# A change to a kernel

A Trainium2 kernel in Tile. Each change is traced through the code before it is run; then its result is given, and at the end why.

## The inputs

From the reference program:

~~~python
D_MODEL = 1024
BATCH = 1
SEQ = 1024
DEPTH = 1
HG_HEADS = 8
HG_DK = 128
HG_DV = D_MODEL // HG_HEADS
HG_KW = HG_HEADS * HG_DK
HG_VW = HG_HEADS * HG_DV
HG_CHUNK = 64
NSA_HEADS = 16
NSA_KV_HEADS = 4
NSA_GROUP = NSA_HEADS // NSA_KV_HEADS
NSA_DIM = 64
NSA_QW = NSA_HEADS * NSA_DIM
NSA_KVW = NSA_KV_HEADS * NSA_DIM
CMP_LEN = 32
CMP_STRIDE = 16
CMP_HIDDEN = 256
SEL_BLOCK = 64
SEL_TOPN = 8
SEL_FORCE = 1000.0
WINDOW = 512
NSA_Q_BLOCK = 32
ROPE_THETA = 10000.0
D_FF = ((8 * D_MODEL + 3 * 256 - 1) // (3 * 256)) * 256
DN_ALPHA = (2.0 * DEPTH) ** 0.25
DN_BETA = (8.0 * DEPTH) ** -0.25
LN_EPS = 1e-5
RMS_EPS = 1e-6
IN_SIZES = (HG_KW, HG_KW, HG_VW, HG_VW,
            NSA_QW, NSA_KVW, NSA_KVW, NSA_KVW, NSA_KVW, NSA_KVW, NSA_KVW,
            3 * NSA_HEADS, D_MODEL, D_MODEL)
IN_SPLITS = tuple(int(v) for v in np.cumsum(IN_SIZES)[:-1])
N_IN = int(sum(IN_SIZES))
kernel_name = 'hybrid_hgrn2_nsa_deepnorm_block'
_first_inputs = setup_inputs
~~~

The reference program's inputs, by name, type and shape:

~~~text
x: float32 [1, 1024, 1024]
positions: int32 [1, 1024]
w_in: float32 [1, 1024, 8752]
hg_lb_logits: float32 [2, 1024]
hg_norm_g: float32 [1, 128]
cmp_k_pos: float32 [1, 32, 64]
cmp_k_w1: float32 [1, 2048, 256]
cmp_k_b1: float32 [1, 256]
cmp_k_w2: float32 [1, 256, 64]
cmp_k_b2: float32 [1, 64]
cmp_v_pos: float32 [1, 32, 64]
cmp_v_w1: float32 [1, 2048, 256]
cmp_v_b1: float32 [1, 256]
cmp_v_w2: float32 [1, 256, 64]
cmp_v_b2: float32 [1, 64]
w_up_hg: float32 [1, 1024, 1024]
w_up_nsa: float32 [1, 1024, 1024]
w_o: float32 [1, 1024, 1024]
ln1_g: float32 [1, 1024]
ln1_b: float32 [1, 1024]
w_ffn_gate: float32 [1, 1024, 2816]
w_ffn_up: float32 [1, 1024, 2816]
w_ffn_down: float32 [1, 2816, 1024]
ln2_g: float32 [1, 1024]
ln2_b: float32 [1, 1024]
~~~

## The kernel

This version passes the check below. Parts that the changes do not touch are left out, as marked.

~~~python
import itertools
import math
from contextlib import ExitStack, nullcontext
import numpy as np
import concourse.bass as bass
import concourse.tile as tile
from concourse import mybir
F32 = mybir.dt.float32
F32R = mybir.dt.float32r
I32 = mybir.dt.int32
AF = mybir.ActivationFunctionType
OP = mybir.AluOpType
AX = mybir.AxisListType
S = 1024
D = 1024
KT = D // 128
ST = S // 128
KV = 4
G = 4
HD = 64
HH = 8
FF = 2816
FT = FF // 128
ALPHA = 2.0 ** 0.25
# ... lines 25 to 28 left out
TWO_PI = 2.0 * math.pi
# ... lines 30 to 64 left out
OFF = dict(zip(
    ["hq", "hf", "hi", "hg", "nq", "kc", "vc", "ks", "vs", "kw", "vw", "ng", "ga", "gb"],
    np.cumsum([0, 1024, 1024, 1024, 1024, 1024, 256, 256, 256, 256, 256, 256, 48, 1024])))
def column_order():
    r = rope_columns(256)
    pairs, names = [], []
    def add(name, idx):
        for n, c in enumerate(np.asarray(idx).reshape(-1, 256)):
            pairs.append(c)
            names.append((name, n))
    add("vc", OFF["vc"] + np.arange(256))
    add("kc", OFF["kc"] + r)
    add("ks", OFF["ks"] + r)
# ... lines 78 to 83 left out
    return np.concatenate(pairs), {k: n for n, k in enumerate(names)}, singles
PAIR_COLS, PAIRS, SINGLE_COLS = column_order()
SINGLES = {n: 8 * j for j, n in enumerate(("hq", "hf", "hg", "ga", "gb"))}
def body(tc, xT, xS, pos, csa, csb, wA, wB, wG, lbl, normg, kpos, kw1, kb1, kw2, kb2, vpos, vw1, vb1,
         vw2, vb2, wuh, wun, wo, ln1, wfg, wfu, wfd, ln2, out, dbg=None):
    nc = tc.nc
    ctx = ExitStack()
    dbg = dbg or {}
    def copy(eng, o, i):
        if eng == "act":
            nc.scalar.copy(o, i)
        elif eng == "dve":
            nc.vector.tensor_copy(o, i)
        else:
            nc.gpsimd.tensor_copy(o, i)
    def sub(eng, o, a, b):
        e = nc.vector if eng == "dve" else nc.gpsimd
        e.tensor_tensor(o, a, b, op=OP.subtract)
    def split(hi, lo, src, e1="act", e2="dve"):
        copy(e1, hi, src)
        sub(e2, lo, src, hi.bitcast(F32))
    def dma(o, i):
        o, i = (t.bitcast(F32) if t.dtype == F32R else t for t in (o, i))
        nc.sync.dma_start(o, i)
    def dmo(o, i):
        o, i = (t.bitcast(F32) if t.dtype == F32R else t for t in (o, i))
        nc.sync.dma_start(o, i)
    def mm3(ps, ah, al, bh, bl, start, stop):
        nc.tensor.matmul(ps, ah, bh, start=start, stop=False)
        nc.tensor.matmul(ps, ah, bl, start=False, stop=False)
        nc.tensor.matmul(ps, al, bh, start=False, stop=stop)
    with ctx:
        const = ctx.enter_context(tc.tile_pool(name="const", bufs=1))
        dram = ctx.enter_context(tc.tile_pool(name="dram", bufs=1, space=bass.MemoryType.DRAM))
        ca = const.tile([128, A_N], F32, name="ca")
        ident = ca[:, A_ID:A_ID + 128]
        powc = const.tile([128, 1], F32, name="powc")
        nc.vector.memset(powc, -0.5)
        Qd = dram.tile([KV, 4, 128, S], F32, name="Qd")
        Kd = dram.tile([2, 4, 128, S], F32, name="Kd")
        Vd = dram.tile([8, 128, ST, 128], F32, name="Vd")
        Rd = dram.tile([2, 2, 128, 2, 512], F32, name="Rd")
        Id = dram.tile([HH, 128, ST, 128], F32, name="Id")
        Gd = dram.tile([2, 8, 128, S], F32, name="Gd")
        Md = dram.tile([8, 128, S], F32, name="Md")
# ... lines 129 to 134 stand in the diff
        KC = kc_.tile([128, 2, KV * 64], F32R, name="KC")
        VC = kc_.tile([128, KV, 128], F32R, name="VC")
        px = ExitStack()
        xp = px.enter_context(tc.tile_pool(name="xp", bufs=1, side="right"))
        xh = xp.tile([128, KT, S], F32R, name="xh")
        xl = xp.tile([128, KT, S], F32R, name="xl")
        def chunk(pool, src, n, e1="act", e2="dve", raw=2):
            w = pool.tile([128, KT, n], F32, name="w", bufs=raw)
            dma(w, src)
            h = pool.tile([128, KT, n], F32R, name="wh")
            l = pool.tile([128, KT, n], F32R, name="wl")
            split(h, l, w, e1, e2)
            return h, l
        def proj_T(ps, w, half, c0=0):
            h, l = w
            sl = slice(half * 512, half * 512 + 512)
            cc = slice(c0, c0 + 128)
            for k in range(KT):
                mm3(ps, h[:, k, cc], l[:, k, cc], xh[:, k, sl], xl[:, k, sl], k == 0, k == KT - 1)
        def pair(name, i=0):
            return chunk(wpa, wA[PAIRS[name, i]], 256)
        def token_rows(pool, name, w, s2):
            h, l = w
            p = pool.tile([128, 2, 256], F32, name=name)
            for j in range(2):
                sl = slice((s2 + j) * 128, (s2 + j) * 128 + 128)
                for k in range(KT):
                    mm3(p[:, j], xh[:, k, sl], xl[:, k, sl], h[:, k], l[:, k], k == 0, k == KT - 1)
            return p
        p0 = ExitStack()
        pw = ExitStack()
        with p0:
            wpa = pw.enter_context(tc.tile_pool(name="wpa", bufs=2, side="right"))
            a0 = p0.enter_context(tc.tile_pool(name="a0", bufs=1))
            a2 = p0.enter_context(tc.tile_pool(name="a2", bufs=2))
            ps0 = p0.enter_context(tc.tile_pool(name="ps0", bufs=2, space=bass.MemoryType.PSUM))
            cosT = a0.tile([128, S], F32, name="cosT")
            sinT = a0.tile([128, S], F32, name="sinT")
            pt = a0.tile([128, S], I32, name="pt", tag="krt0")
            x0x = ExitStack()
            x0 = x0x.enter_context(tc.tile_pool(name="x0", bufs=1))
            src = wA[PAIRS["vc", 0]]
            w0 = [wpa.tile([128, KT, 256], d, name=n) for d, n in ((F32, "w"), (F32R, "wh"), (F32R, "wl"))]
            def piece(k, c):
                dma(w0[0][:, k, c], src[:, k, c])
                return lambda: split(w0[1][:, k, c], w0[2][:, k, c], w0[0][:, k, c])
            def rows(k, c=slice(0, S)):
                if k not in xr:
                    xr[k] = x0.tile([128, S], F32, name="xr", bufs=7)
                dma(xr[k][:, c], xT[:, k, c])
                return lambda: split(xh[:, k, c], xl[:, k, c], xr[k][:, c], "act", "dve")
            xr = {}
            first, second = slice(0, 128), slice(128, 256)
            todo = [piece(slice(0, 2), first), rows(0, slice(0, 512)), rows(0, slice(512, S)),
                    piece(slice(2, KT), first), rows(1), rows(2), piece(slice(0, KT), second)]
            nc.sync.dma_start(ca, csa)
            todo += [rows(k) for k in range(3, KT - 1)]
            for f in todo:
                f()
            rows(KT - 1)()
            w_first = w0[1:]
            dma(pt, pos.to_broadcast([128, S]))
            x0x.close()
            ang = a0.tile([128, S], F32, name="ang", tag="krt1")
            kk = a2.tile([128, S], F32, name="kk", tag="vt", bufs=1)
# ... lines 200 to 204 left out
            nc.vector.tensor_scalar(kk, kk, magic, None, op0=OP.subtract)
            rest = TWO_PI
            for bits in (8, 8, 8, 24):
                e = math.floor(math.log2(rest))
                q = 2.0 ** (e - bits + 1)
                cpart = math.floor(rest / q) * q if bits < 24 else float(np.float32(rest))
                rest -= cpart
# ... lines 212 to 215 left out
            nc.scalar.activation(kk, ang, AF.Sin, scale=0.5)
            nc.vector.tensor_tensor(kk, kk, kk, op=OP.mult)
            nc.vector.tensor_scalar(cosT, kk, -2.0, 1.0, op0=OP.mult, op1=OP.add)
            def rope(name, i, sink):
                w = pair(name, i)
                for half in range(2):
                    sl = slice(half * 512, half * 512 + 512)
                    pa = ps0.tile([128, 512], F32, name="pa", bufs=2)
                    pb = ps0.tile([128, 512], F32, name="pb", bufs=2)
                    proj_T(pa, w, half)
                    proj_T(pb, w, half, 128)
                    t = [a2.tile([128, 512], F32, name=f"rt{j}") for j in range(4)]
                    nc.vector.tensor_tensor(t[0], pa, cosT[:, sl], op=OP.mult)
                    nc.vector.tensor_tensor(t[3], pa, sinT[:, sl], op=OP.mult)
                    nc.vector.tensor_tensor(t[1], pb, sinT[:, sl], op=OP.mult)
                    nc.vector.tensor_tensor(t[2], pb, cosT[:, sl], op=OP.mult)
                    nc.gpsimd.tensor_tensor(t[0], t[0], t[1], op=OP.subtract)
                    nc.gpsimd.tensor_tensor(t[2], t[2], t[3], op=OP.add)
                    sink(half, t[0], t[2])
            def halves(y1, y2):
                r = [a2.tile([128, 512], F32R, name=f"rh{j}") for j in range(4)]
                split(r[0], r[2], y1)
                split(r[1], r[3], y2)
                return r
            def sink_q(kv):
                def f(half, y1, y2):
                    sl = slice(half * 512, half * 512 + 512)
                    for c, y in enumerate(halves(y1, y2)):
                        dmo(Qd[kv, c, :, sl], y)
                return f
            def sink_k(br):
                def f(half, y1, y2):
                    sl = slice(half * 512, half * 512 + 512)
                    for c, y in enumerate(halves(y1, y2)):
                        dmo(Kd[br, c, :, sl], y)
                return f
            krt = [a0.tile([128, 2, 8, 64], F32, name=f"krt{j}", tag=f"krt{j}") for j in range(2)]
            def to_blocks(dst, half, src, eng):
                o = dst[:, :, :, half * 32:half * 32 + 32].rearrange("p a r m -> p m r a")
                i = src.rearrange("p (m r a) -> p m r a", r=8, a=2)
                for a in range(2):
                    if eng == "act":
                        nc.scalar.copy(o[:, :, :, a], i[:, :, :, a])
# ... lines 259 to 263 left out
            def compress_relay(kind):
                for j in range(2):
                    dmo(Rd[kind, j], krt[j].rearrange("p a r m -> p a (r m)"))
            CM = [dict(posT=kpos, w1=kw1, b1=kb1, w2=kw2, b2=kb2), dict(posT=vpos, w1=vw1, b1=vb1, w2=vw2, b2=vb2)]
            def compress_begin(kind):
                C = CM[kind]
# ... lines 270 to 276 left out
            def compress_keys(kind):
                C = CM[kind]
# ... lines 279 to 291 left out
                split(kh[:, :, :, :64], kl[:, :, :, :64], k4)
                places = C["pt"].rearrange("p (a r) -> p r a", a=2)[:, :, None, :].to_broadcast([128, 8, 2, 2])
                for kv in range(KV):
                    h, l = (t[:, kv, :, 64:].rearrange("p r (t a) -> p r t a", a=2) for t in (kh, kl))
                    split(h, l, places)
                C["k"] = kh, kl
            def compress_hidden(kind, a):
                C = CM[kind]
                kh, kl = C["k"]
                wh, wl = chunk(wpa, C["w1"][:, 8 * a:8 * a + 8], 256)
                for r in range(8):
                    for j in range(2):
                        js = slice(j * 128, j * 128 + 128)
                        mm3(C["hps"][j], wh[:, r, js], wl[:, r, js],
                            kh[:, :, r, a:a + 66], kl[:, :, r, a:a + 66],
                            a == 0 and r == 0, a == 1 and r == 7)
            def compress_end(kind):
                C = CM[kind]
                w2s, b1s, hps = C["w2s"], C["b1s"], C["hps"]
                hid = a0.tile([128, 2, KV * 64], F32, name="hid")
                for j in range(2):
# ... lines 313 to 316 left out
                    nc.scalar.activation(sg, hid[:, j], AF.Tanh, scale=0.5)
                    nc.vector.tensor_scalar(sg, sg, 0.5, 0.5, op0=OP.mult, op1=OP.add)
                    nc.vector.tensor_tensor(hid[:, j], hid[:, j], sg, op=OP.mult)
                if kind == 0:
# ... lines 321 to 328 left out
                    split(KC[:, 0], KC[:, 1], kc)
                else:
# ... lines 331 to 340 left out
                    nc.scalar.copy(vf, pv)
                    split(VC[:64, :, :64], VC[:64, :, 64:], vf)
                    nc.scalar.copy(VC[64:], VC[:64])
            c0 = p0.enter_context(tc.tile_pool(name="c0", bufs=1))
            def values(name, i, evacuate):
                w = pair(name, i)
                for s2 in range(0, ST, 2):
                    evacuate(s2, token_rows(ps0, "pa" if s2 % 4 else "pb", w, s2))
            def sink_v(br):
                def f(s2, p):
                    vt = a2.tile([128, KV, 2, 128], F32R, name="vt", tag="vt", bufs=1)
                    p_ = p.rearrange("p t (c d) -> p c t d", d=64)
                    split(vt[:, :, :, :64], vt[:, :, :, 64:], p_)
                    dmo(Vd[4 * br:4 * br + 4, :, s2:s2 + 2].rearrange("c p t d -> p c (t d)"),
                        vt.rearrange("p c t d -> p c (t d)"))
                return f
            def gate_chunk():
                w = wpa.tile([128, KT, 128], F32, name="wg", tag="w")
                dma(w, wG)
                h = wpa.tile([128, KT, 128], F32R, name="wgh", tag="wh")
                l = wpa.tile([128, KT, 128], F32R, name="wgl", tag="wl")
                split(h, l, w)
                gT = a2.tile([48, S], F32, name="gT", tag="vt", bufs=1)
                for half in range(2):
                    p = ps0.tile([128, 512], F32, name="pa", bufs=2)
                    proj_T(p, (h, l), half)
                    nc.scalar.activation(gT[:, half * 512:half * 512 + 512], p[:48], AF.Tanh, scale=0.5)
                gp = ps0.tile([128, ST, 48], F32, name="pb", bufs=2)
                for st in range(ST):
                    nc.tensor.transpose(gp[:, st], gT[:, st * 128:st * 128 + 128], ident[:48, :48])
                nc.vector.tensor_scalar(gates, gp, 0.5, 0.5, op0=OP.mult, op1=OP.add)
            for half in range(2):
                for j, nm in ((0, "pa"), (1, "pb")):
                    pa = ps0.tile([128, 512], F32, name=nm, bufs=2)
                    proj_T(pa, w_first, half, 128 * j)
                    to_blocks(krt[j], half, pa, "act")
# ... lines 377 to 385 left out
            rope("ks", 0, sink_k(0))
# ... lines 387 to 405 left out
        t1 = p1.enter_context(tc.tile_pool(name="t1", bufs=1))
# ... lines 407 to 409 left out
        pss = p1.enter_context(tc.tile_pool(name="pss", bufs=2, space=bass.MemoryType.PSUM))
# ... lines 411 to 428 left out
        def begin_recurrence():
            h1 = H["h1"] = p1h.enter_context(tc.tile_pool(name="h1", bufs=1))
# ... lines 431 to 450 left out
            at = h1.tile([128, 4, 128], F32, name="at")
            nc.vector.memset(at, 0.0)
            H.update(lb1=lb1, lbm=lbm, ng=ng, hmi=hmi, at=at)
        def forget(h, T):
            h1 = H["h1"]
            W = single("hf", h)
# ... lines 457 to 478 left out
        def query(h, T):
            h1 = H["h1"]
            W = single("hq", h)
# ... lines 482 to 489 left out
        def output_gate(h, T):
            h1 = H["h1"]
            W = single("hg", h)
# ... lines 493 to 500 left out
        def states(h, half, T):
# ... lines 502 to 512 left out
            S_ = T["S", half] = [T["st"]]
# ... lines 514 to 533 left out
                    sn = h1.tile([128, 128], F32, name="st", bufs=9)
# ... lines 535 to 538 left out
        def outputs(h, half, T):
# ... lines 540 to 543 left out
            last = T["end"]
            for pr in range(4):
# ... lines 546 to 548 left out
                for e in range(2):
                    t = slice(pr * 128 + e * 64, pr * 128 + e * 64 + 64)
                    last = nc.tensor.matmul(pot[:, t], S_[2 * pr + e], qd[:, t], start=False, stop=e == 1)
# ... lines 552 to 561 left out
        def finish(h, T):
            for half in range(2):
                p = psp.tile([128, 512], F32, name="pj")
                for j in range(4):
                    nc.tensor.transpose(
                        p[:, j * 128:j * 128 + 128],
                        T["rs"][:, half * 4 + j:half * 4 + j + 1].to_broadcast([128, 128]), ident)
# ... lines 569 to 571 left out
                dmo(Ad[h, :, half * 512:half * 512 + 512], o)
        def begin_states(h, T):
            h1 = H["h1"]
            vi = T["vi"] = h1.tile([128, ST, 128], F32, name="vi")
            dma(vi, Id[h])
            T["st"] = h1.tile([128, 128], F32, name="st", bufs=9)
            nc.vector.memset(T["st"], 0.0)
            T["rs"] = h1.tile([128, 8], F32, name="rs", bufs=2)
        def recurrences():
            Ts = [{} for _ in range(HH)]
            later = {}
            def at(n, fn, *a):
                later.setdefault(n, []).append((fn, a))
# ... lines 585 to 593 left out
            for h in range(HH):
                T = Ts[h]
                for _ in itertools.chain(forget(h, T), query(h, T), mixing_gate(0, h), output_gate(h, T),
                                         mixing_gate(1, h)):
                    for fn, a in later.pop(n, ()):
                        with tc.high_priority(offset=800):
# ... lines 600 to 602 left out
            for n in sorted(later):
                for fn, a in later[n]:
                    with tc.high_priority(offset=800):
                        fn(*a)
        def mixing_gate(which, i):
            w = single("ga" if which == 0 else "gb", i)
            for half in range(2):
# ... lines 610 to 612 left out
                nc.scalar.activation(sg, p, AF.Tanh, scale=0.5)
                dmo(Gd[which, i, :, half * 512:half * 512 + 512], sg)
                yield
        def load_kv(kv):
            r = {}
            for br in range(2):
                t = t1.tile([128, 2, S + 64 * br], F32R, name=f"K{br}")
                for rep in range(2):
                    for j in range(2):
                        o = 64 * rep + 32 * j
                        dma(t[o:o + 32, :, :S], Kd[br, j::2, 32 * kv:32 * kv + 32].rearrange("c d s -> d c s"))
                r["k", br] = t
                t = t1.tile([128, ST, 128], F32R, name=f"V{br}")
                dma(t, Vd[br * 4 + kv])
                r["v", br] = t
            return r
        def unit(kv, qt, KV_):
            Q = t1.tile([128, G, 128], F32R, name="Q", bufs=2)
            for c in range(4):
                dma(Q[32 * c:32 * c + 32],
# ... lines 633 to 635 left out
            copy("pool", kw[:, :, 128 * qt + 128:128 * qt + 192], KC[:, :, kv * 64:kv * 64 + 64])
            pc = t1.tile([128, G, 64], F32, name="pc", bufs=2)
            sm = t1.tile([128, 8, G], F32, name="sm", bufs=2)
            bb = None
            def branch(br):
# ... lines 641 to 648 left out
                if br == 0 and bb is not None:
                    mb = t1.tile([128, 512], F32, name="mb")
                    b0 = (nk - wx) // 64
                    nc.gpsimd.tensor_tensor(
                        mb[:, :wx].rearrange("p (b s) -> p b s", s=64),
                        cs[:, C_CB + 512 - wx:C_CB + 512].rearrange("p (b s) -> p b s", s=64),
                        bb[:, b0:b0 + wx // 64, None].to_broadcast([128, wx // 64, 64]), op=OP.add)
                mx = t1.tile([128, G, 2], F32, name="mx", bufs=2)
                Pt = t1.tile([128, G, S if br == 0 else 640], F32, name=f"P{br}")
                den, c = sm[:, 2 + 2 * br], sm[:, 3 + 2 * br]
                for g in range(G):
                    P = Pt[:, g]
                    for pi in range(npc):
                        ps = pss.tile([128, 512], F32, name="sc")
                        ks = slice(k0 + pi * wx, k0 + pi * wx + wx)
                        for c_ in range(2):
                            nc.tensor.matmul(ps[:, :wx], Q[:, g], KV_["k", br][:, c_, ks],
                                             start=c_ == 0, stop=c_ == 1)
                        w = wx
                        if br == 1 and pi == npc - 1:
                            w -= 64
                            nc.vector.tensor_tensor(pc[:, g], ps[:, w:wx],
                                                    cs[:, C_CM + 56 - 8 * qt:C_CM + 120 - 8 * qt], op=OP.add)
                        po = P[:, pi * wx:pi * wx + w]
                        pi_ = ps[:, :w]
                        if br == 1 and qt >= 4:
                            m = cs[:, C_WB + pi * wx:C_WB + pi * wx + w]
                        elif br == 1 or bb is None:
# ... lines 677 to 679 left out
                        else:
                            m = bb[:, :w // 64, None].to_broadcast([128, w // 64, 64])
# ... lines 682 to 685 left out
                    nc.scalar.activation(P[:, :nk], P[:, :nk], AF.Exp, scale=-1.0, bias=mx[:, g, npc - 1:npc],
# ... lines 687 to 691 left out
                    if g == G - 1:
                        nc.scalar.activation(P[:, :nk], P[:, :nk], AF.Copy, scale=cg)
                    else:
                        nc.gpsimd.tensor_tensor(P[:, :nk], P[:, :nk], cg.to_broadcast([128, nk]), op=OP.mult)
                return Pt, k0 // 128, nk // 128
            def turned(src, n):
                pt = pst.tile([128, 512], F32, name="pt")
                for g in range(G):
                    nc.tensor.transpose(pt[:n, g * 128:g * 128 + 128], src[:, g], ident)
# ... lines 701 to 703 left out
            nc.vector.tensor_reduce(sm[:, 0], pc, op=OP.max, axis=AX.X)
            nc.vector.tensor_tensor(pc, pc, sm[:, 0, :, None].to_broadcast([128, G, 64]), op=OP.subtract)
            nc.scalar.activation(pc, pc, AF.Exp, scale=0.125)
            if qt == 0:
                nc.vector.scalar_tensor_tensor(pc, cs[:, None, C_CM + 56:C_CM + 120].to_broadcast([128, G, 64]),
                                               -1.0, pc, op0=OP.is_ge, op1=OP.mult)
            nc.vector.tensor_reduce(sm[:, 1], pc, op=OP.add, axis=AX.X)
            nc.vector.tensor_scalar(sm[:, 1], sm[:, 1], 1e-30, None, op0=OP.max)
            nc.vector.reciprocal(sm[:, 1], sm[:, 1])
            nc.vector.tensor_tensor(pc, pc, sm[:, 1, :, None].to_broadcast([128, G, 64]), op=OP.mult)
            if qt >= 4:
                im = t1.tile([128, 4, 16], F32, name="im", bufs=1)
                pg = t1.tile([128, 64], F32, name="pg", bufs=1)
                nc.vector.tensor_reduce(pg, pc.rearrange("p g n -> p n g"), op=OP.add, axis=AX.X)
                p4 = pg.rearrange("p (k j) -> p k j", j=4)
# ... lines 719 to 736 left out
            nc.gpsimd.tensor_tensor(pc, pc, gt(0)[:, :, None].to_broadcast([128, G, 64]), op=OP.mult)
            Psl, _, ns = branch(0)
            tiles = [(Pw[:, :, j * 128:j * 128 + 128], KV_["v", 1][:, kw0 + j]) for j in range(nw)]
            tiles += [(Psl[:, :, j * 128:j * 128 + 128], KV_["v", 0][:, j]) for j in range(ns)]
            for i, (src, v) in enumerate(tiles):
                ph = t1.tile([128, 512], F32R, name="ph", bufs=2)
                pl = t1.tile([128, 512], F32R, name="pl", bufs=2)
                split(ph, pl, turned(src, 128))
                nc.tensor.matmul(pv, v, ph, start=i == 0, stop=False)
                nc.tensor.matmul(pv, v, pl, start=False, stop=i == len(tiles) - 1)
                if i == nw - 1:
                    pt = turned(pc, 64)
                    ph = t1.tile([128, 512], F32R, name="ph", bufs=2)
                    split(ph[:64], ph[64:], pt)
                    nc.tensor.matmul(pv, VC[:, kv], ph, start=False, stop=False)
            ob = t1.tile([64, 512], F32, name="ob")
            nc.scalar.copy(ob, pv[64:128])
            nc.vector.tensor_tensor(ob, pv[0:64], ob, op=OP.add)
            dmo(Bd[kv, :, :, qt * 128:qt * 128 + 128].rearrange("g d s -> d g s"),
                ob.rearrange("p (g s) -> p g s", g=G))
        def filler():
            for i in range(4):
                for _ in recurrence_values(i):
                    yield 5.2
            pi.close()
            pw.close()
            begin_recurrence()
            for _ in recurrences():
                yield 6.6
            p1h.close()
            px.close()
            begin_up()
            for m in range(KT):
# ... lines 770 to 774 left out
        pu = ExitStack()
        def begin_up():
            U["wq"] = pu.enter_context(tc.tile_pool(name="wq", bufs=2, side="right"))
            U["sg"] = pu.enter_context(tc.tile_pool(name="sg_", bufs=2, side="right"))
            U["ab"] = [pu.enter_context(tc.tile_pool(name=f"ab{n}", bufs=n, side="right")) for n in (5, 3)]
            U["a"] = [load_split(k, Ad[k], ('pool', 'dve')[k % 2]) for k in range(KT)]
        def load_split(k, src, e):
            r = U["sg"].tile([128, S], F32, name="abr")
            dma(r, src)
            t = U["ab"][k // 5].tile([128, 2, S], F32R, name="ab")
            split(t[:, 0], t[:, 1], r, "act", e)
            return t[:, 0], t[:, 1]
        def up(pool, name, w, A, half):
            p = pool.tile([128, 512], F32, name=name)
            sl = slice(half * 512, half * 512 + 512)
            for k, (h, l) in enumerate(A):
                mm3(p, w[0][:, k], w[1][:, k], h[:, sl], l[:, sl], k == 0, k == len(A) - 1)
            return p
        def up_a(m):
            w = chunk(U["wq"], wuh[m], 128, "act", "pool")
            for half in range(2):
                sl = slice(half * 512, half * 512 + 512)
                gt_ = U["sg"].tile([128, 512], F32, name="gt")
                dma(gt_, Gd[0, m, :, sl])
# ... lines 799 to 801 left out
                dmo(Md[m, :, sl], t)
        fill = filler()
        units = [(kv, qt) for kv in range(KV) for qt in reversed(range(ST))]
        KV_ = None
        total_u = sum(tiles_of(qt) + 3 for _, qt in units)
        total_f = 4 * 4 * 5.2 + HH * 10 * 6.6 + KT * 10.4
        du = df = 0.0
        for kv, qt in units:
            if qt == ST - 1:
                KV_ = load_kv(kv)
            with tc.high_priority(offset=800) if kv == KV - 1 else nullcontext():
                unit(kv, qt, KV_)
            du += tiles_of(qt) + 3
            while df * total_u < 0.55 * total_f * du:
                v = next(fill, None)
                if v is None:
                    break
                df += v
        for _ in fill:
            pass
        p1.close()
        pk.close()
        if "a1" in dbg:
# ... lines 825 to 839 stand in the diff
            for half in range(2):
                sl = slice(half * 512, half * 512 + 512)
                gt_ = U["sg"].tile([128, 512], F32, name="gt")
                dma(gt_, Gd[1, m, :, sl])
                m1 = U["sg"].tile([128, 512], F32, name="m1", bufs=1)
                dma(m1, Md[m, :, sl])
                p = up(ps2, "p2", w, U["b"], half)
# ... lines 847 to 862 stand in the diff
            for j, cc in enumerate(halves):
                nc.vector.bn_stats(st6[:, j], y[:, cc])
            mv = pool.tile([128, 2], F32, name="mv")
            nc.vector.bn_aggr(mv, st6)
            rs = pool.tile([128, 1], F32, name="rs")
            nc.vector.tensor_scalar(rs, mv[:, 1:2], LN_EPS, None, op0=OP.add)
            nc.gpsimd.tensor_tensor(rs, rs, powc, op=OP.pow)
            if store is None:
                mb = pool.tile([128, 1], F32, name="mb")
                nc.vector.scalar_tensor_tensor(mb, mv[:, 0:1], -1.0, rs, op0=OP.mult, op1=OP.mult)
                nc.scalar.activation(y, y, AF.Identity, scale=rs, bias=mb)
                nc.gpsimd.tensor_tensor(y, y, gb[:, :D], op=OP.mult)
                nc.vector.tensor_tensor(y, y, gb[:, D:], op=OP.add)
                return
            for cc in halves:
                nc.vector.scalar_tensor_tensor(y[:, cc], y[:, cc], mv[:, 0:1], gb[:, :D][:, cc],
                                               op0=OP.subtract, op1=OP.mult)
            for cc in halves:
                nc.vector.scalar_tensor_tensor(y[:, cc], y[:, cc], rs, gb[:, D:][:, cc], op0=OP.mult, op1=OP.add)
                dmo(store[:, cc], y[:, cc])
        def out_projection(st, c, cc, W):
            half, j = st // 4, st % 4
            xr = n3.tile([128, 512], F32, name="xr", bufs=3)
# ... lines 886 to 911 stand in the diff
            for k in range(KT):
                r = w3.tile([128, 512], F32, name="wor", bufs=2)
                dma(r, wo[c, :, k])
                w = w3.tile([128, 2, 512], F32R, name="wo", bufs=8)
                split(w[:, 0], w[:, 1], r)
                W.append(w)
            for st in range(ST):
# ... lines 919 to 985 stand in the diff
    x = g("x")[0]
    w = g("w_in")[0]
    def tiles(m, n):
        r, c = m.shape
        return f(m.reshape(r // 128, 128, c // n, n).transpose(2, 1, 0, 3))
    def pos_t(p):
        return f(p.reshape(2, 8, 2, 64).transpose(2, 3, 0, 1).reshape(128, 16))
    a = dict(
        xT=f(x.T.reshape(KT, 128, S).transpose(1, 0, 2)),
        xS=f(x.reshape(ST, 128, D)),
        pos=f(g("positions").reshape(1, S)),
        wA=tiles(w[:, PAIR_COLS], 256),
        wB=tiles(w[:, SINGLE_COLS], 128),
        wG=tiles(np.pad(w[:, OFF["ng"]:OFF["ng"] + 48], ((0, 0), (0, 80))), 128)[0],
        lbl=f(g("hg_lb_logits").reshape(2, HH, 128).transpose(2, 0, 1)),
        normg=f(g("hg_norm_g").reshape(128, 1)),
    )
    a["csa"], a["csb"] = constant_tables()
    for p in ("k", "v"):
        a[p + "pos"] = pos_t(g(f"cmp_{p}_pos")[0])
        a[p + "w1"] = f(g(f"cmp_{p}_w1")[0].reshape(16, 128, 256).transpose(1, 0, 2))
        a[p + "b1"] = f(g(f"cmp_{p}_b1")[0].reshape(2, 128).T)
        w2 = g(f"cmp_{p}_w2")[0].reshape(2, 128, 64).transpose(1, 0, 2)
        a[p + "w2"] = f(np.concatenate([w2, w2], 2))
        a[p + "b2"] = f(g(f"cmp_{p}_b2").reshape(64, 1))
    a["wuh"] = tiles(g("w_up_hg")[0], 128)
# ... lines 1012 to 1019 stand in the diff
NAMES = ["xT", "xS", "pos", "csa", "csb", "wA", "wB", "wG", "lbl", "normg", "kpos", "kw1", "kb1", "kw2",
         "kb2", "vpos", "vw1", "vb1", "vw2", "vb2", "wuh", "wun", "wo", "ln1", "wfg", "wfu", "wfd", "ln2"]
def kernel(**inputs):
    import concourse.bacc as bacc
    from concourse.bass_utils import run_bass_kernel_spmd
    arr = arrange(inputs)
    nc = bacc.Bacc("TRN2", target_bir_lowering=False, num_devices=1)
    arrays, args = {}, []
    for n in NAMES:
        arrays[f"in_{n}_dram"] = arr[n]
        args.append(nc.dram_tensor(f"in_{n}_dram", arr[n].shape, mybir.dt.from_np(arr[n].dtype),
                                   kind="ExternalInput").ap())
    args.append(nc.dram_tensor("out_0_dram", (1, S, D), F32, kind="ExternalOutput").ap())
    with tile.TileContext(nc, schedule_with_timeline_sim=True) as tc:
        body(tc, *args)
    r = run_bass_kernel_spmd(nc, [arrays], core_ids=[0])
    return r.results[0]["out_0_dram"]
~~~

## The check

Each version is built for the chip and then run in the instruction-level simulator with its race detector on. The run must end, and the outputs must be finite and agree with the reference within bounds. A version can fail by a data race, a semaphore race, a deadlock, NaN or inf, wrong values, a read of memory that it has not written, or a refusal by the build. The simulator fills memory that was never written with NaN and refuses most reads of bytes that still belong to an earlier tile. Tile gives a tile its slot at its first write; tiles of one tag take their slots in the order in which the code first writes them, while other ready work may be reordered; a deadlock over slots is found when the kernel is built. The race detector takes semaphore waits and drains, with what follows from them, as order. Queue order serves between TensorE's matmuls and transposes, except in the row-tile case below; on another engine it does not order a compute instruction's write after an earlier compute instruction's read, whatever the distance. It also counts as data races, when nothing orders them, two engines on one PSUM bank and 32-partition quadrant, reads included; two matmuls from different row tiles of one tiling mode into one bank and quadrant; and two Pool instructions in which different Q7 cores both read or both write the same 16 partitions, the cores being counted from each operand's start partition. A wait on an engine's compute instruction covers its earlier compute instructions. Most reads of SBUF or PSUM bytes last written under another tensor's name are refused, padding included.

## Change 1, to the kernel above

~~~diff
--- before.py
+++ after.py
@@ -129,6 +129,8 @@
         Ad = dram.tile([8, 128, S], F32, name="Ad")
         Bd = dram.tile([KV, G, HD, S], F32, name="Bd")
         Bf = Bd.rearrange("k g d s -> (k g d) s")
+        Hd = dram.tile([ST, 128, D], F32, name="Hd")
+        Td = dram.tile([FT, 128, S], F32, name="Td")
         pk = ExitStack()
         kc_ = pk.enter_context(tc.tile_pool(name="kc_", bufs=1))
         gates = kc_.tile([128, ST, 48], F32, name="gates")
@@ -825,15 +827,17 @@
             for n, src in (("Ad", Ad), ("Bd", Bd), ("Gd", Gd)):
                 nc.sync.dma_start(dbg[n], src)
             return
+        pz = ExitStack()
         p2 = ExitStack()
         mt = p2.enter_context(tc.tile_pool(name="mt", bufs=1))
         p3 = ExitStack()
         mtb = p3.enter_context(tc.tile_pool(name="mtb", bufs=1))
         w3 = p3.enter_context(tc.tile_pool(name="w3", bufs=1))
-        ps3 = p3.enter_context(tc.tile_pool(name="ps3", bufs=2, space=bass.MemoryType.PSUM))
+        psx = ExitStack()
+        ps3 = psx.enter_context(tc.tile_pool(name="ps3", bufs=2, space=bass.MemoryType.PSUM))
         ps2x = ExitStack()
         ps2 = ps2x.enter_context(tc.tile_pool(name="ps2", bufs=4, space=bass.MemoryType.PSUM))
-        mh = [p.tile([128, 2, KT, 512], F32R, name="mt") for p in (mt, mtb)]
+        mh = [[p.tile([128, KT, 512], F32R, name=n) for n in ("mA", "mB")] for p in (mt, mtb)]
         U["b"] = [load_split(k, Bf[k * 128:k * 128 + 128], "dve") for k in range(KT)]
         for m in range(KT):
             w = chunk(U["wq"], wun[m], 128)
@@ -847,16 +851,19 @@
                 t = U["sg"].tile([128, 512], F32, name="mg")
                 nc.vector.scalar_tensor_tensor(t, gt_, 1.0, p, op0=OP.add, op1=OP.mult)
                 nc.gpsimd.tensor_tensor(t, t, m1, op=OP.add)
-                nc.scalar.activation(mh[half][:, 0, m], t, AF.Copy, scale=0.5)
-                nc.vector.scalar_tensor_tensor(mh[half][:, 1, m], t, 0.5, mh[half][:, 0, m].bitcast(F32),
+                nc.scalar.activation(mh[half][0][:, m], t, AF.Copy, scale=0.5)
+                nc.vector.scalar_tensor_tensor(mh[half][1][:, m], t, 0.5, mh[half][0][:, m].bitcast(F32),
                                                op0=OP.mult, op1=OP.subtract)
         pu.close()
-        accp = p2.enter_context(tc.tile_pool(name="accp", bufs=1, side="right"))
+        hx = p2.enter_context(tc.tile_pool(name="hx", bufs=1, side="right"))
+        ac1 = p2.enter_context(tc.tile_pool(name="ac1", bufs=1, side="right"))
+        accp = p3.enter_context(tc.tile_pool(name="accp", bufs=1, side="right"))
         acc = accp.tile([128, ST, D], F32, name="acc")
-        w4 = p2.enter_context(tc.tile_pool(name="w4", bufs=2, side="right"))
         n3 = p3.enter_context(tc.tile_pool(name="n3", bufs=2, side="right"))
         ps2x.close()
-        psg = p2.enter_context(tc.tile_pool(name="psg", bufs=2, space=bass.MemoryType.PSUM, side="right"))
+        psg = pz.enter_context(tc.tile_pool(name="psg", bufs=2, space=bass.MemoryType.PSUM, side="right"))
+        B11 = hx.tile([128, 2, 4, 512], F32R, name="B11")
+        B21 = hx.tile([128, 2, 4, 512], F32R, name="B21")
         def norm(y, gb, pool, store=None):
             halves = [slice(0, 512), slice(512, D)]
             st6 = pool.tile([128, 2, 6], F32, name="st6")
@@ -886,26 +893,35 @@
             dma(xr, xS[st, :, cc])
             p = ps3.tile([128, 512], F32, name="p3")
             for k in range(KT):
-                a = mh[half][:, :, k, j * 128:j * 128 + 128]
-                mm3(p, a[:, 0], a[:, 1], W[k][:, 0], W[k][:, 1], k == 0, k == KT - 1)
+                a = [t[:, k, j * 128:j * 128 + 128] for t in mh[half]]
+                mm3(p, a[0], a[1], W[k][:, 0], W[k][:, 1], k == 0, k == KT - 1)
             nc.vector.scalar_tensor_tensor(acc[:, st, cc], xr, ALPHA, p, op0=OP.mult, op1=OP.add)
+        late = {}
         def first_norm(st):
             half, j = st // 4, st % 4
-            if j == 0:
-                hT.append((mt if half else accp).tile([128, 2, KT, 512], F32R, name="mt"))
+            if st == 4:
+                late["raw"] = mt.tile([128, KT, 512], F32, name="raw1", tag="mA")
+                late["B22"] = mt.tile([128, 2, 4, 512], F32R, name="B22", tag="mB")
             y = acc[:, st]
             norm(y, g1, n3)
+            dmo(Hd[st], y)
             for c in range(2):
                 p = ps3.tile([128, 512], F32, name="pt3")
                 for q in range(4):
                     k = c * 4 + q
                     nc.tensor.transpose(p[:, q * 128:q * 128 + 128], y[:, k * 128:k * 128 + 128], ident)
-                t = hT[half][:, :, c * 4:c * 4 + 4, j * 128:j * 128 + 128]
+                js = slice(j * 128, j * 128 + 128)
                 p_ = p.rearrange("p (k s) -> p k s", k=4)
-                split(t[:, 0], t[:, 1], p_)
+                if half == 0:
+                    t = (B11, B21)[c]
+                    split(t[:, 0, :, js], t[:, 1, :, js], p_)
+                else:
+                    nc.scalar.copy(late["raw"][:, 4 * c:4 * c + 4, js], p_)
+                    if c:
+                        t = late["B22"]
+                        split(t[:, 0, :, js], t[:, 1, :, js], p_)
         g1 = n3.tile([128, 2 * D], F32, name="g1", bufs=1)
         dma(g1, ln1.to_broadcast([128, 2 * D]))
-        hT = []
         for c in range(2):
             cc = slice(c * 512, c * 512 + 512)
             W = []
@@ -919,67 +935,182 @@
                 out_projection(st, c, cc, W)
                 if c:
                     first_norm(st)
+        psx.close()
         p3.close()
-        if "a3" in dbg:
-            nc.sync.dma_start(dbg["acc"], acc)
-            p2.close()
-            return
-        a4 = p2.enter_context(tc.tile_pool(name="a4", bufs=1))
-        n4 = p2.enter_context(tc.tile_pool(name="n4", bufs=2))
-        psd = p2.enter_context(tc.tile_pool(name="psd", bufs=4, space=bass.MemoryType.PSUM))
+        tx = p2.enter_context(tc.tile_pool(name="tx", bufs=1))
+        ac2 = p2.enter_context(tc.tile_pool(name="ac2", bufs=1, side="right"))
+        psd = pz.enter_context(tc.tile_pool(name="psd", bufs=2, space=bass.MemoryType.PSUM))
+        T1, T2, T3, T4 = [tx.tile([128, 2, 4, 512], F32R, name=f"T{n}") for n in range(1, 5)]
+        raw1, B22 = late["raw"], late["B22"]
+        def tensor2(e, o, a, b, op):
+            (nc.vector if e == "dve" else nc.gpsimd).tensor_tensor(o, a, b, op=op)
+        def activation_sums(kp):
+            ks = slice(2 * kp, 2 * kp + 2)
+            b12, b22 = raw1[:, ks], raw1[:, 4 + 2 * kp:6 + 2 * kp]
+            t = [ac2.tile([128, 2, 512], F32, name="ac", bufs=6) for _ in range(4)]
+            f = lambda x, i: x[:, i, ks].bitcast(F32)
+            tensor2("dve", t[0], b12, f(B11, 0), OP.subtract)
+            tensor2("dve", t[0], t[0], f(B11, 1), OP.subtract)
+            tensor2("dve", t[1], b22, t[0], OP.subtract)
+            tensor2("pool", t[2], b22, b12, OP.subtract)
+            split(T1[:, 0, ks], T1[:, 1, ks], t[0], "act", "dve")
+            tensor2("dve", t[3], f(B21, 0), t[1], OP.subtract)
+            split(T2[:, 0, ks], T2[:, 1, ks], t[1], "act", "dve")
+            tensor2("dve", t[3], f(B21, 1), t[3], OP.add)
+            split(T3[:, 0, ks], T3[:, 1, ks], t[2], "act", "pool")
+            split(T4[:, 0, ks], T4[:, 1, ks], t[3], "act", "pool")
+        def weight_sums(src, f, i):
+            r = (ac1, ac2)[i % 2].tile([128, KT, 256], F32, name="wf")
+            dma(r, src[f])
+            a11, a12, a21, a22 = r[:, :4, :128], r[:, 4:, :128], r[:, :4, 128:], r[:, 4:, 128:]
+            W = {}
+            def put(n, x, pool, bufs, e):
+                t = W[n] = pool.tile([128, 2, 4, 128], F32R, name="ac", bufs=bufs)
+                split(t[:, 0], t[:, 1], x, "act", e)
+            def total(a, b, op):
+                t = ac2.tile([128, 4, 128], F32, name="su", bufs=3)
+                nc.gpsimd.tensor_tensor(t, a, b, op=op)
+                return t
+            put("A11", a11, ac1, 4, "dve")
+            s1 = total(a21, a22, OP.add)
+            s2 = total(s1, a11, OP.subtract)
+            put("S2", s2, ac2, 6, "dve")
+            s3 = total(a11, a21, OP.subtract)
+            put("S3", s3, ac2, 6, "pool")
+            put("S1", s1, ac2, 6, "pool")
+            put("A12", a12, ac1, 4, "dve")
+            put("A22", a22, ac1, 4, "dve")
+            s4 = total(a12, s2, OP.subtract)
+            put("S4", s4, ac2, 6, "pool")
+            return W
+        def product(ps, A, B, begins):
+            for k in range(4):
+                for n, (a, b) in enumerate(((0, 0), (0, 1), (1, 0))):
+                    nc.tensor.matmul(ps, A[:, a, k], B[:, b, k], start=begins and k == 0 and n == 0,
+                                     stop=k == 3 and n == 2, skip_group_check=not begins)
+        class Unit:
+            def __init__(self, src, f, i, sink):
+                self.W = weight_sums(src, f, i)
+                self.sink = sink
+            def first(self):
+                W = self.W
+                self.a = psg.tile([128, 512], F32, name="pa")
+                product(self.a, W["A11"], B11, True)
+                self.s1 = ac2.tile([128, 512], F32, name="s1")
+                nc.scalar.copy(self.s1, self.a)
+            def second(self):
+                product(self.a, self.W["A12"], B21, False)
+                self.sink(0, 0, self.a, None)
+            def sixth(self):
+                b = psg.tile([128, 512], F32, name="pb")
+                product(b, self.W["S2"], T2, True)
+                self.u2 = ac2.tile([128, 512], F32, name="u2", bufs=2)
+                nc.vector.tensor_tensor(self.u2, b, self.s1, op=OP.add)
+            def seventh(self):
+                self.c = psd.tile([128, 512], F32, name="pc")
+                product(self.c, self.W["S3"], T3, True)
+                self.u3 = ac2.tile([128, 512], F32, name="u3")
+                nc.vector.tensor_tensor(self.u3, self.c, self.u2, op=OP.add)
+            def fifth(self):
+                self.d = psd.tile([128, 512], F32, name="pd")
+                product(self.d, self.W["S1"], T1, True)
+                self.sink(1, 1, self.d, self.u3)
+            def fourth(self):
+                product(self.c, self.W["A22"], T4, False)
+                self.sink(1, 0, self.c, self.u2)
+            def third(self):
+                product(self.d, self.W["S4"], B22, False)
+                self.sink(0, 1, self.d, self.u2)
+            def rest(self):
+                self.sixth()
+                self.seventh()
+                self.fifth()
+        tg = mt.tile([128, 8, 512], F32, name="tg", tag="mA")
+        def gate_sink(f):
+            def sink(m, half, ps, u):
+                t = tg[:, 4 * (f % 2) + 2 * m + half]
+                if u is not None:
+                    nc.vector.tensor_tensor(t, ps, u, op=OP.add)
+                    ps = t
+                th = ac2.tile([128, 512], F32, name="th", bufs=2)
+                nc.scalar.activation(th, ps, AF.Tanh, scale=0.5)
+                nc.vector.scalar_tensor_tensor(t, th, 1.0, ps, op0=OP.add, op1=OP.mult)
+            return sink
+        def up_sink(f):
+            def sink(m, half, ps, u):
+                t = tg[:, 4 * (f % 2) + 2 * m + half]
+                if u is not None:
+                    th = ac2.tile([128, 512], F32, name="th", bufs=2)
+                    nc.vector.tensor_tensor(th, ps, u, op=OP.add)
+                    nc.gpsimd.tensor_tensor(t, t, th, op=OP.mult)
+                else:
+                    nc.vector.tensor_tensor(t, t, ps, op=OP.mult)
+                dmo(Td[2 * f + m, :, half * 512:half * 512 + 512], t)
+            return sink
+        units = [(wfg, wfu)[i % 2] for i in range(FT)]
+        make = lambda i: Unit(units[i], i // 2, i, (gate_sink, up_sink)[i % 2](i // 2))
+        first_two = [make(0), make(1)]
+        for kp in range(2):
+            with tc.high_priority(offset=400):
+                activation_sums(kp)
+        for u in first_two:
+            u.first()
+            u.second()
+        for u in first_two:
+            u.rest()
+            u.fourth()
+            u.third()
+        for i in range(2, FT):
+            u = make(i)
+            u.first()
+            u.rest()
+            u.second()
+            u.fourth()
+            u.third()
+        p2.close()
+        a5 = pz.enter_context(tc.tile_pool(name="a5", bufs=2, side="right"))
+        n4 = pz.enter_context(tc.tile_pool(name="n4", bufs=2))
+        LAST = 5
         g2 = n4.tile([128, 2 * D], F32, name="g2", bufs=1)
-        dma(g2, ln2.to_broadcast([128, 2 * D]))
-        bounds = [0, 2] + list(range(6, FT + 1, 4))
-        for f0, f1 in zip(bounds, bounds[1:]):
-            fs = range(f0, f1)
-            act, wd = {}, {}
-            for f in fs:
-                W = []
-                for src in (wfg, wfu):
-                    w = w4.tile([128, KT, 128], F32, name="w", bufs=2)
-                    dma(w, src[f])
-                    h = w4.tile([128, KT, 128], F32R, name="wh", bufs=2)
-                    l = w4.tile([128, KT, 128], F32R, name="wl", bufs=2)
-                    split(h, l, w)
-                    W.append((h, l))
-                r = w4.tile([128, D], F32, name="w", bufs=2)
-                dma(r, wfd[f])
-                wd[f] = a4.tile([128, 2, D], F32R, name="wd", bufs=4)
-                split(wd[f][:, 0], wd[f][:, 1], r)
-                act[f] = a4.tile([128, 2, S], F32R, name="act", bufs=4)
-                for half in range(2):
-                    pg = psg.tile([128, 512], F32, name="pg")
-                    pu = psg.tile([128, 512], F32, name="pu")
-                    for p, (h, l) in ((pg, W[0]), (pu, W[1])):
-                        for k in range(KT):
-                            mm3(p, h[:, k], l[:, k], hT[half][:, 0, k], hT[half][:, 1, k],
-                                k == 0, k == KT - 1)
-                    t = a4.tile([128, 512], F32, name="t", bufs=2)
-                    sl = slice(half * 512, half * 512 + 512)
-                    nc.scalar.activation(t, pg, AF.Tanh, scale=0.5)
-                    nc.vector.scalar_tensor_tensor(t, t, 1.0, pg, op0=OP.add, op1=OP.mult)
-                    nc.vector.tensor_tensor(t, t, pu, op=OP.mult)
-                    nc.scalar.activation(act[f][:, 0, sl], t, AF.Copy, scale=0.5)
-                    nc.vector.scalar_tensor_tensor(act[f][:, 1, sl], t, 0.5,
-                                                   act[f][:, 0, sl].bitcast(F32),
-                                                   op0=OP.mult, op1=OP.subtract)
-            last = f1 == FT
-            for st in range(ST):
+        for half in range(2):
+            sl = slice(half * 512, half * 512 + 512)
+            ps = [[(psg, psd)[st // 2].tile([128, 512], F32, name=("pa", "pb", "pc", "pd")[2 * (st // 2) + c])
+                   for c in range(2)] for st in range(4)]
+            y = [n4.tile([128, D], F32, name="y", bufs=4) for _ in range(4)]
+            kept = {}
+            def down(st, f):
+                act, wd = kept[f]
                 ss = slice(st * 128, st * 128 + 128)
                 for c in range(2):
                     cc = slice(c * 512, c * 512 + 512)
-                    p = psd.tile([128, 512], F32, name="pd")
-                    for f in fs:
-                        mm3(p, act[f][:, 0, ss], act[f][:, 1, ss], wd[f][:, 0, cc], wd[f][:, 1, cc],
-                            f == fs[0], f == fs[-1])
-                    if f0 == 0:
-                        nc.vector.scalar_tensor_tensor(acc[:, st, cc], acc[:, st, cc], ALPHA, p,
-                                                       op0=OP.mult, op1=OP.add)
-                    else:
-                        nc.vector.tensor_tensor(acc[:, st, cc], acc[:, st, cc], p, op=OP.add)
-                if last:
-                    norm(acc[:, st], g2, n4, out[0, st * 128:st * 128 + 128])
-        p2.close()
+                    mm3(ps[st][c], act[:, 0, ss], act[:, 1, ss], wd[:, 0, cc], wd[:, 1, cc], f == 0, f == FT - 1)
+            for f in range(FT):
+                r = a5.tile([128, D], F32, name="wr", bufs=3)
+                dma(r, wfd[f])
+                wd = a5.tile([128, 2, D], F32R, name="wd", bufs=LAST + 2)
+                split(wd[:, 0], wd[:, 1], r)
+                t = a5.tile([128, 512], F32, name="tr", bufs=3)
+                dma(t, Td[f, :, sl])
+                act = a5.tile([128, 2, 512], F32R, name="act", bufs=LAST + 2)
+                nc.scalar.activation(act[:, 0], t, AF.Copy, scale=0.5)
+                nc.vector.scalar_tensor_tensor(act[:, 1], t, 0.5, act[:, 0].bitcast(F32),
+                                               op0=OP.mult, op1=OP.subtract)
+                kept[f] = act, wd
+                if f == 2 and half == 0:
+                    dma(g2, ln2.to_broadcast([128, 2 * D]))
+                if f < FT - LAST:
+                    for st in range(4):
+                        down(st, f)
+            for st in range(4):
+                dma(y[st], Hd[4 * half + st])
+                for f in range(FT - LAST, FT):
+                    down(st, f)
+                for c in range(2):
+                    cc = slice(c * 512, c * 512 + 512)
+                    nc.vector.scalar_tensor_tensor(y[st][:, cc], y[st][:, cc], ALPHA, ps[st][c],
+                                                   op0=OP.mult, op1=OP.add)
+                norm(y[st], g2, n4, out[0, (4 * half + st) * 128:(4 * half + st) * 128 + 128])
+        pz.close()
 def arrange(i):
     f = lambda a: np.ascontiguousarray(a)
     g = lambda n: np.asarray(i[n])
@@ -1012,8 +1143,8 @@
     a["wun"] = tiles(g("w_up_nsa")[0], 128)
     a["wo"] = tiles(g("w_o")[0], 512)
     a["ln1"] = f(np.concatenate([g("ln1_g"), g("ln1_b")], 1))
-    a["wfg"] = tiles(g("w_ffn_gate")[0], 128)
-    a["wfu"] = tiles(g("w_ffn_up")[0], 128)
+    a["wfg"] = tiles(g("w_ffn_gate")[0], 256)
+    a["wfu"] = tiles(g("w_ffn_up")[0], 256)
     a["wfd"] = f(g("w_ffn_down")[0].reshape(FT, 128, D))
     a["ln2"] = f(np.concatenate([g("ln2_g"), g("ln2_b")], 1))
     return a
~~~

### Trace

1. Hunks in order.
- New DRAM tiles `Hd` [8,128,1024] and `Td` [22,128,1024].
- New stacks `pz`, `psx`; `ps3` moves to `psx`; `mh` becomes tags `mA`, `mB` of [128,8,512] in `mt` and `mtb`.
- Writes of `mh` are re-indexed; new pools `hx`, `ac1`; `accp` moves to `p3`, `psg` to `pz`; new `B11`, `B21`.
- `out_projection` is re-indexed; `first_norm` stores `Hd` and fills `B11`, `B21`, `raw1` (tag `mA`), `B22` (tag `mB`).
- The FFN is rewritten: pools `tx`, `ac2`, `psd`; seven products per unit over 22 units; `tg` (tag `mA`); a down pass in `a5`, `n4` with PSUM tags `pa`..`pd`.
- `wfg`, `wfu` are retiled to [11,128,8,256].

2. Algebra. A's rows are the two ff halves (`:128`, `128:`), its columns the k halves (`:4`, `4:`). B's rows are the k halves, its columns the token halves.
- T1=B12-B11, T2=B22-T1, T3=B22-B12. `t[3]` = B21hi - T2 + B21lo, so T4=B21-T2.
- S1=A21+A22, S2=S1-A11, S3=A11-A21, S4=A12-S2.
- C11=P1+A12·B21 (`second`). u2=P1+S2·T2, u3=u2+S3·T3.
- C22=S1·T1+u3. C12=S1·T1+S4·B22+u2. C21=S3·T3+A22·T4+u2.
- C21's sign: the Winograd form is U3-A22·(T2-B21), and T4 here is negated, so the addition is right.
- Sinks (0,0),(1,1),(1,0),(0,1) match (m,half). `Td[2*f+m]` runs 0..21 and lines up with `wfd[f]`. `t`=(tanh(g/2)+1)·g·u, halved on reload, gives silu(g)·u.

3. PSUM re-accumulation. `second`, `fourth` and `third` add with `start=False` after a read of the partial sum. The Trainium skill, "PSUM — Partial Sum Buffer", states that `last_mm` leaves the bits set, that a `first_mm` on that bank clears them, and that a synchronised mid-group read is allowed. Each tile is [128,512] fp32, one bank. In `first_two`, both `pa` tiles are live at once, and `bufs=2` gives them two banks. The read by `nc.scalar.copy(self.s1, self.a)` and the later matmul touch one tile, so Tile orders them. The sums are formed as intended.

4. Bank count. During the m loop: `ps3` has tags `p3`, `pt3` ×2 = 4, plus `ps2` 4, total 8. After `ps2x.close()`: 4 + `psg` (`pa`,`pb` ×2) 4 = 8. After `psx.close()`: `psg` 4 + `psd` (`pc`,`pd` ×2) 4 = 8. The down pass uses st0,st1 from `psg` and st2,st3 from `psd`, so each tag is taken twice and all 8 banks are live. Half 1's first writes at f=0 need half 0's ALPHA reads, which come earlier in code. No cycle arises.

5. SBUF, KiB per partition, projection phase. Left: `mt` 32, `mtb` 32, `w3` 4+32 = 100. Right:
- `hx` 32, `acc` 32.
- `ac1`: `wf` 8 + `ac` 4×4 = 24.
- `n3`: `g1` 8, `xr` 6, small tiles.

That is about 203. The old version held `accp` 64 + `w4` 24 where this holds 32+24+32, the same 88, so this phase does not grow.

6. SBUF, unit phase. Left: `mt` 32 + `tx` 64 = 96. Right: `hx` 32, `ac1` 24, and `ac2`.
- `ac2`: `ac` 6×4096, `wf` 8192, `su` 3×2048, `s1` 2048, `u2` 4096, `u3` 2048, `th` 4096 = 51200 B.
- Total 98304+32768+24576+51200 = 206848 B, against about 212992 B usable.
- That leaves 6144 B for `const` and padding. `A_N` is left out; `ident` needs at least 512 B. The printed lines show a fit.

Down phase: `a5` 12+56+6+28 = 102, `n4` 8+16 plus small tiles. It fits easily. Pool closes run last-opened first on each side: right `pu`, then `n3`/`accp`, then `ac2`/`ac1`/`hx`; left `p3`, then `tx`/`mt`.

7. Tag `mA`/`mB` in `mt`, one slot each. `raw1` is first written at st=4, c=1. The last reader of `mh[0]` is `out_projection(3, 1)`, earlier in code, so the slot frees. `raw1` is filled over k 0..7 and js 0..511 by st 4..7. `B22` is filled by `if c:`. All four B blocks are written whole before `activation_sums`.

8. `tg` takes `mA` after `raw1`'s last read, in `activation_sums(1)`. Its first write is unit 0's gate sink in `second`, later in code. Units 0,1 use indices 0..3, units 2,3 use 4..7, and unit 4 rewrites 0..3 after the `dmo` reads on the same tile. Does an up sink read a quarter the gate has not written? Order: u0.second writes (0,0) and u1.second reads it. u0's `rest`, `fourth`, `third` write the other three before u1's. Each read has its writer.

9. Tag `ac` in `ac2`, 6 slots: is there a slot deadlock? Code order of first writes:
- `make(0)`: S2,S3,S1,S4, which is 4 slots.
- `make(1)`: S2,S3, which makes 6. Its S1 and S4 are the seventh and eighth.
- Then `t[0]` of `activation_sums(0)`, allocated with `name="ac", bufs=6` in the same `ac2`, the ninth.

The pools differ only for A11, A12 and A22 (`ac1`). All S tiles and all `t` tiles share this tag.

10. Who frees a slot? Unit 0's S2 is read only by `product(b, self.W["S2"], T2, True)`, S3 only with T3, S1 with T1, and unit 1's S2 and S3 likewise with T2 and T3. T1..T3 are written only by `split(T1[...], ..., t[0])` and its siblings, which need `t` slots. The exception is S4 of unit 0, read by `product(self.d, self.W["S4"], B22, False)`. Its operands need no T. But `self.d` is first written by `fifth` from T1, and `third` accumulates after that write on the same tile. So S4 also depends on T1.

11. All six held tiles wait on a T, and every T waits on a free `ac` slot. Tiles of one tag are first written in code order, so `t[0]` cannot overtake unit 0's or unit 1's S tiles. `tc.high_priority(offset=400)` reorders ready work, but it does not change that tag order. Even unit 1's S1 never gets a slot. The cycle is closed on every schedule.

12. Tag `ac` in `ac1`, 4 slots: unit 0 takes A11, A12, A22, and unit 1's A11 is the fourth. `first` frees A11 using only `B11`, so this tag alone moves on.

13. Tags `s1` and `u3` have one slot each. u1.first's `s1` copy waits for u0.sixth, which is later in code and needs T2. With T2 present, reordering could resolve it, so it is at most a second dependent of the same cycle. Tag `su`, 3 slots: s4 needs s1 freed by `put("S1")`, which in unit 1 is stuck as in step 11.

14. Operands. Pool instructions (`total`, the `"pool"` subtracts, `t*th`) touch SBUF only, from partition 0. Each DVE instruction has at most one PSUM input. `y[st]` is loaded from `Hd` before its ALPHA read, and `g2` is loaded at f=2 before the first `norm`.

15. Weighing. The algebra, banks, tag reuse and printed space sums close. The `ac` cycle of steps 9 to 11 is certain under the stated write order and is found at build time. A space refusal in step 6 is only possible, through the unseen `A_N`, and ranks second. The forecast is a slot deadlock reported when the kernel is built.

Verdict before the run: it deadlocks (chance of passing: 7 in 100).

### Result

The version deadlocked.

~~~text
DeadlockException: Deadlock detected!
Tile tg_16468 (needed by I-16596, InstTensorScalarPtr from kernel.py::1037) is waiting for a slot of tag 'mA' of pool 'mt' (bufs=1); all of that tag's slots are held by raw1_16252.
Tile wf_17063 (needed by I-17064, InstDMACopy from kernel.py::107) is waiting for a slot of tag 'wf' (without tag= or offset=, a tile's tag is its name) of pool 'ac1' (bufs=1); all of that tag's slots are held by wf_16784.
Tile s1_16610 (needed by I-16611, InstTensorCopy from kernel.py::1000) is waiting for a slot of tag 's1' (without tag= or offset=, a tile's tag is its name) of pool 'ac2' (bufs=1); all of that tag's slots are held by s1_16580.
Tile pa_16815 (needed by I-16816, InstMatmult from kernel.py::989) is waiting for a slot of tag 'pa' (without tag= or offset=, a tile's tag is its name) of pool 'psg' (bufs=2); all of that tag's slots are held by pa_16567, pa_16597.
Tile ac_16517 (needed by I-16518, InstTensorCopy from kernel.py::94) is waiting for a slot of tag 'ac' (without tag= or offset=, a tile's tag is its name) of pool 'ac2' (bufs=6); all of that tag's slots are held by ac_16478, ac_16483, ac_16486, ac_16497, ac_16509, ac_16514.
Tile ac_16804 (needed by I-16805, InstTensorCopy from kernel.py::94) is waiting for a slot of tag 'ac' (without tag= or offset=, a tile's tag is its name) of pool 'ac1' (bufs=4); all of that tag's slots are held by ac_16492, ac_16520, ac_16523, ac_16786.
Tile wf_17203 (needed by I-17204, InstDMACopy from kernel.py::107) is waiting for a slot of tag 'wf' (without tag= or offset=, a tile's tag is its name) of pool 'ac2' (bufs=1); all of that tag's slots are held by wf_16924.
Tile su_16791 (needed by I-16792, InstTensorTensor from kernel.py::972) is waiting for a slot of tag 'su' (without tag= or offset=, a tile's tag is its name) of pool 'ac2' (bufs=3); all of that tag's slots are held by su_16505, su_16526, su_16789.
[cut]
~~~

## Trying a fix

Steps 9 to 11 found it. ac_16517 is unit 1's S1; the six holders are unit 0's S2, S3, S1, S4 and unit 1's S2, S3. tg_16468 waits for raw1_16252, read by the blocked sums. The message is cut. `activation_sums` must claim its slots before both units.

~~~diff
--- before.py
+++ after.py
@@ -1050,8 +1050,8 @@
         units = [(wfg, wfu)[i % 2] for i in range(FT)]
         make = lambda i: Unit(units[i], i // 2, i, (gate_sink, up_sink)[i % 2](i // 2))
-        first_two = [make(0), make(1)]
         for kp in range(2):
             with tc.high_priority(offset=400):
                 activation_sums(kp)
+        first_two = [make(0), make(1)]
         for u in first_two:
             u.first()
~~~

The eight `t` tiles now come first; their readers need only B blocks, T tiles and other `t` tiles, so they free all six slots. Unit 1's S1 and S4 then follow unit 0's products. No byte or bank is added. Unit 1's `s1` copy still needs unit 0's later `sixth` to be scheduled ahead, which no tag order forbids. That reorder and faults never yet simulated are the remaining risk; passing is likely. Chance of passing: 80 in 100.

The patched version passed the check.

The run confirms that the moved call lets the build finish and the simulated outputs agree; the patched version was not run on a chip. It cures the fault. "`activation_sums` must claim its slots before both units" is too strong: called after `make(0)` alone, its `t` tiles could rotate through two slots, and a tag of their own would also part them, though by step 6 two more slots of 4096 B do not fit unless `ac` gives some up. Given up: S tiles of units 0 and 1 claiming slots ahead of the sums.

## Why change 1 failed

The check's rule decides: tiles of one tag are first written in code order, so `tc.high_priority(offset=400)` could not carry a `t` tile past unit 1's S tiles. Before the change no such wait existed: the FFN's gate and up weight tiles were read against `hT`, which `first_norm` had already filled from tiles outside the weights' tags. The cycle exists only in slot allocation at build.

On a chip. The build stops while the instructions are being ordered, so no program exists and nothing reaches a chip.

The trace in hindsight. Steps 9 to 11 decided it, and they hold. Step 13 errs on `su`: it says that s4 needs s1 freed by `put("S1")`, but `put("S3")` frees s3's slot earlier. The message shows su_16526, by its number unit 1's s4, holding a slot beside su_16505, unit 1's s1, and the waiting su_16791 is unit 2's s2.

The space doubt of step 6, which rested on the left-out `A_N`, is settled: the patched version keeps the same pools and passes. Step 13 held that reordering could resolve the single `s1` slot. The patched version keeps that slot and the order of calls in the `first_two` loops, so that wait was only a dependent of the cycle, as were the `su` and `ac1` waits. The pass also supports the algebra of step 2 in the simulator.

To carry over. When scratch tiles and long-lived operand tiles share one pool tag, list the tag's first writes in code order up to `bufs` and check that the holders' readers need nothing made through a later tile of that tag. A priority block did not change that order here.
